# A change to a kernel

A Trainium2 kernel in raw Bass for eight cores. Each change is traced through the code before it is run; then its result is given, and at the end why.

## The inputs

From the reference program:

~~~python
D_MODEL = 1024
BATCH = 16
SEQ = 2048
DEPTH = 1
DEC_BATCH = 4
DEC_SEQ = 4096
PAST_LEN = 128
D_FF = 2816
CHUNK = 128
A_WIDTH = 512
A_GROUPS = 8
A_GROUP_DIM = A_WIDTH // A_GROUPS
B_HEADS = 4
HEAD_DIM = 64
B_QK = B_HEADS * 2 * HEAD_DIM
B_V = B_HEADS * 2 * HEAD_DIM
Q_BLOCK = 128
N_BUCKETS = 32
MAX_DISTANCE = 128
IN_COLS = 2 * A_WIDTH + 2 * B_QK + B_V + 2 * D_MODEL
EPS = 1e-6
kernel_name = "hybrid_sgu_diffattn_macaron_encoder"
def setup_inputs(seed: int = 0) -> dict:
    key = jax.random.key(seed)
    ks = iter(jax.random.split(key, 40))
    nrm = lambda shape, s: jax.random.normal(next(ks), shape, jnp.float32) * s
    gain = lambda shape: 1.0 + nrm(shape, 0.01)
    L = DEPTH
    return {
        "x_prompt": nrm((BATCH, SEQ, D_MODEL), 1.0),
        "x_sample": nrm((DEC_BATCH, DEC_SEQ, D_MODEL), 1.0),
        "rel_bias": nrm((N_BUCKETS, B_HEADS), 0.5),
        "ffn1_norm": gain((L, D_MODEL)),
        "ffn1_w_in": nrm((L, D_MODEL, 2 * D_FF), D_MODEL ** -0.5),
        "ffn1_w_out": nrm((L, D_FF, D_MODEL), D_FF ** -0.5),
        "mix_norm": gain((L, D_MODEL)),
        "w_in": nrm((L, D_MODEL, IN_COLS), D_MODEL ** -0.5),
        "gate_bias": nrm((L, 2 * D_MODEL), 0.02),
        "sgu_norm": gain((L, A_WIDTH)),
        "sgu_w": nrm((L, A_GROUPS, CHUNK, CHUNK), CHUNK ** -0.5),
        "sgu_b": 1.0 + nrm((L, A_GROUPS, CHUNK), 0.02),
        "q_norm": gain((L, HEAD_DIM)),
        "k_norm": gain((L, HEAD_DIM)),
        "lambda_q1": nrm((L, HEAD_DIM), 0.1),
        "lambda_k1": nrm((L, HEAD_DIM), 0.1),
        "lambda_q2": nrm((L, HEAD_DIM), 0.1),
        "lambda_k2": nrm((L, HEAD_DIM), 0.1),
        "diff_subln": gain((L, 2 * HEAD_DIM)),
        "w_proj_a": nrm((L, A_WIDTH, D_MODEL), A_WIDTH ** -0.5),
        "w_proj_b": nrm((L, B_V, D_MODEL), B_V ** -0.5),
        "w_out": nrm((L, D_MODEL, D_MODEL), D_MODEL ** -0.5),
        "ffn2_norm": gain((L, D_MODEL)),
        "ffn2_w_in": nrm((L, D_MODEL, 2 * D_FF), D_MODEL ** -0.5),
        "ffn2_w_out": nrm((L, D_FF, D_MODEL), D_FF ** -0.5),
        "final_norm": gain((L, D_MODEL)),
    }
~~~

## The kernel

This version passes the check below. Parts that the changes do not touch are left out, as marked.

~~~python
import math
import numpy as np
import concourse.bass as bass
import concourse.mybir as mybir
from concourse.bass_utils import run_bass_kernel_spmd
from contextlib import ExitStack
F32 = mybir.dt.float32
BF16 = mybir.dt.bfloat16
AF = mybir.ActivationFunctionType
ALU = mybir.AluOpType
AX = mybir.AxisListType
D = 1024
DFF = 2816
EPS = 1e-6
GELU_A = math.sqrt(0.044715)
GELU_C = math.sqrt(2.0 / math.pi)
LAMBDA_INIT = 0.8 - 0.6 * math.exp(0.0)
NTOK = 6144
ARENA_BYTES = 210944
MASK = -30000.0
class Op:
    __slots__ = ("eng", "fn", "deps", "is_dma", "ch", "ch_idx", "signaled", "tick")
    def __init__(self, eng, fn, is_dma=False, ch=None):
        self.eng = eng
        self.fn = fn
        self.deps = []
        self.is_dma = is_dma
        self.ch = ch
        self.ch_idx = 0
        self.signaled = False
        self.tick = 0
class Prog:
    ENGS = ["pe", "act", "dve", "pool", "sp"]
    def __init__(self, nc):
        self.nc = nc
        self.ops = {e: [] for e in self.ENGS}
        self.last_w = {}
        self.readers = {}
        self.ch_ops = {}
        self.extent = {}
        self.alias = {}
        self.touched = {}
    def place(self, name, lo, hi):
        assert name not in self.extent, name
        self.alias[name] = []
        for other, (a, b) in self.extent.items():
            if a < hi and lo < b:
                self.alias[name].append(other)
                self.alias[other].append(name)
        self.extent[name] = (lo, hi)
    def add(self, eng, fn, reads=(), writes=(), dma_ch=None):
# ... lines 52 to 97 left out
    def emit(self, stack):
        nc = self.nc
        esem = {}
        for e in self.ENGS:
            if e == "sp":
                continue
            esem[e] = stack.enter_context(nc.semaphore("S_" + e))
        chsem = {}
        for i, ch in enumerate(self.ch_ops):
            chsem[ch] = stack.enter_context(nc.semaphore("D%d" % i))
# ... lines 108 to 142 left out
        def _(eng):
            run("pe", eng)
        @block.scalar
        def _(eng):
            run("act", eng)
        @block.vector
        def _(eng):
            run("dve", eng)
        @block.gpsimd
        def _(eng):
            run("pool", eng)
        @block.sync
        def _(eng):
            run("sp", eng)
class Ring:
    def __init__(self, bufs, seq, fill):
        self.seq = seq
        self.fill = fill
        self.loaded = 0
        self.used = 0
        self.where = []
        for i in bufs:
            self._issue(i)
    def _issue(self, buf):
        if self.loaded < len(self.seq):
            self.fill(buf, self.seq[self.loaded])
            self.where.append(buf)
            self.loaded += 1
    def get(self, piece):
        assert self.seq[self.used] == piece, (self.seq[self.used], piece)
        buf = self.where[self.used]
        self.used += 1
        return buf
    def release(self, buf):
        self._issue(buf)
class Recorder:
    def __init__(self):
        self.seq = []
    def get(self, piece):
        self.seq.append(piece)
        return 0
    def release(self, buf):
        pass
class Task:
    __slots__ = ("w", "fn", "deps", "at")
    def __init__(self, w, fn, deps):
        self.w = w
        self.fn = fn
        self.deps = list(deps)
        self.at = None
    def ready(self, now):
        return all(d.at is not None and (lag is None or d.at + lag <= now) for d, lag in self.deps)
class Clock:
    def __init__(self):
        self.now = 0.0
class Filler:
    def __init__(self, tasks, steps, clock, step_us, least_us):
        self.tasks = list(tasks)
        self.total = sum(t.w for t in tasks)
        self.steps = steps
        self.done = 0.0
        self.clock = clock
        self.step_us = step_us
        self.least_us = least_us
# ... lines 207 to 246 left out
def build_program():
    nc = bass.Bass("TRN2", target_bir_lowering=False)
    st = ExitStack()
    H = {}
# ... lines 251 to 259 left out
    ]:
        H[name] = nc.dram_tensor(name, list(shape), F32, kind="ExternalInput")
    y = nc.dram_tensor("y", [NTOK, D], F32, kind="ExternalOutput")
    x1d = nc.dram_tensor("x1d", [NTOK, D], F32)
    x2d = nc.dram_tensor("x2d", [NTOK, D], F32)
    hTd = nc.dram_tensor("hTd", [12, 128, 4096], BF16)
    gscr = nc.dram_tensor("gscr", [4, 128, 512], F32)
    wscr = nc.dram_tensor("wscr", [37, 128, 4096], BF16)
    def bc(h, n, off=0):
        return bass.AP(h, off, [[0, 128], [1, n]])
    with st:
        P = Prog(nc)
        arena = st.enter_context(nc.sbuf_tensor("arena", [128, ARENA_BYTES // 2], BF16))
        PS = [st.enter_context(nc.psum_tensor("ps%d" % i, [128, 1024], F32)) for i in range(4)]
        class Alloc:
            def __init__(self, base, limit=ARENA_BYTES):
                self.off = base
                self.limit = limit
# ... lines 278 to 296 left out
        def A(*args, **kw):
            if not dry[0]:
                P.add(*args, **kw)
        def psbank(i):
            return PS[i // 2][:, (i % 2) * 512:(i % 2) * 512 + 512]
        def psbank_bf(i):
            return psbank(i).bitcast(BF16)
        fx = Alloc(0)
        idb = fx("idb", BF16, [128])
# ... lines 306 to 326 left out
        RBASE = fx.off
        TBASE = 96544
# ... lines 329 to 347 left out
        def act_of(slot):
            return (actT_lo, actT_hi)[slot // 11][:, slot % 11, :]
        def act_name(slot):
            return ("actTlo", "actThi")[slot // 11]
        tv = Alloc(RBASE)
        KT = tv("KT", BF16, [4, 4096])
        V = tv("V", BF16, [32, 4, 129])
        wvb_off = tv.off
        QT = [tv("QT%d" % i, BF16, [4, 512]) for i in range(2)]
        wvb = Alloc(wvb_off)("wvb", BF16, [4096])
        QS = [tv("QS%d" % i, BF16, [4, 512]) for i in range(2)]
        PT = [tv("PT%d" % i, BF16, [1024]) for i in range(3)]
# ... lines 360 to 370 left out
        AT = [tv("AT%d" % i, BF16, [4, 512]) for i in range(3)]
# ... lines 372 to 408 left out
        A("dve", lambda e: e.memset(mhalf, -0.5), writes=["mhalf"])
        def load_gcol(i, nm):
            A("sp", lambda e: e.dma_start(
                out=gcol[:, i, :], in_=H[nm].ap().rearrange("o (k p) -> p (o k)", p=128),
                allow_slow_non_contiguous=True), writes=[("gcol", i)], dma_ch=("gcol", i))
        load_gcol(0, "ffn1_norm")
        conv = []
        def conv_dma(piece, dst, src):
            i = len(conv)
            def go():
                A("pool", lambda e: e.dma_start(out=dst, in_=src), writes=[("wscr", piece, i)], dma_ch=("cv", i % 6))
                conv_of.setdefault(piece, []).append(("wscr", piece, i))
            conv.append(go)
        conv_of = {}
        Q_P, U_P, VA_P, WK_P, WV_P, OC_P, WO_P = 22, 23, 24, 25, 26, 27, 35
        def conv_ffn(h, base):
            win = h.ap().rearrange("(k p) c -> p k c", p=128)
            for pc in range(11):
                d = wscr.ap()[base + pc].rearrange("p (k c) -> p k c", k=8)
                conv_dma(base + pc, d[:, :, 0:256], win[:, :, pc * 256:(pc + 1) * 256])
                conv_dma(base + pc, d[:, :, 256:512], win[:, :, DFF + pc * 256:DFF + (pc + 1) * 256])
# ... lines 430 to 451 left out
        def convert(n):
            for _ in range(n):
                if conv_next[0] < len(conv):
                    conv[conv_next[0]]()
                    conv_next[0] += 1
        def wload(bufs, nm):
            def fill(i, piece):
                n = 3072 if OC_P <= piece < WO_P else 4096
                A("sp", lambda e: e.dma_start(out=bufs[i][:, 0:n], in_=wscr.ap()[piece][:, 0:n]), reads=list(conv_of[piece]),
                  writes=[nm + str(i)], dma_ch=(nm, i))
            return fill
        nblk = [0]
        def rows(t, b):
            return t.ap()[b * 128:(b + 1) * 128, :]
        def rms_of(src, src_res, n, scale, junk, junk_res, ss, rs, key):
            A("dve", lambda e: e.memset(ss, 0.0), writes=[key])
            A("act", lambda e: e.activation(out=junk, in_=src, func=AF.Square, scale=scale, accum_out=ss),
              reads=[src_res, key], writes=[key, junk_res])
            A("pool", lambda e: e.tensor_scalar(out=ss, in0=ss, scalar1=EPS, scalar2=None, op0=ALU.add),
              reads=[key], writes=[key])
            A("pool", lambda e: e.tensor_tensor(out=rs, in0=ss, in1=mhalf[:, 0:1], op=ALU.pow),
              reads=[key, "mhalf"], writes=[key])
        def norm_a(src, src_res, later=None):
            i = nblk[0]
            nblk[0] += 1
# ... lines 477 to 480 left out
            def scale():
                xn = f_xn[i % 2]
                A("act", lambda e: e.mul(out=xn, in_=src, mul=rs), reads=[src_res, key], writes=["f_xn%d" % (i % 2)])
# ... lines 484 to 487 left out
            return i
        def norm_b(i, gi, dst, dst_res):
            xn = f_xn[i % 2]
            bank = 6 + (i % 2)
            for k in range(8):
                A("pe", lambda e, k=k: e.transpose(out=psbank_bf(bank)[:, k * 128:(k + 1) * 128],
                                                   in_=xn[:, k * 128:(k + 1) * 128], identity=idb),
                  reads=["f_xn%d" % (i % 2), "idb"], writes=[("ps", bank)])
            A("dve", lambda e: e.tensor_tensor(
                out=dst, in0=psbank_bf(bank).rearrange("p (k t) -> p k t", k=8),
                in1=gcol[:, gi, :].unsqueeze(2).to_broadcast([128, 8, 128]), op=ALU.mult),
              reads=[("ps", bank), ("gcol", gi)], writes=[dst_res])
        xbn = [0]
        def x_load(src, b):
            i = xbn[0] % 3
            xbn[0] += 1
            A("sp", lambda e: e.dma_start(out=f_xb[i], in_=rows(src, b)),
              reads=[("x2", b)] if src is x2d else [], writes=["f_xb%d" % i], dma_ch=("xb", i))
            return i
        def ffn_stage(second, src, w_in_h, w_out_h, gi, base):
            wo_v = w_out_h.ap().rearrange("(k p) c -> p k c", p=128)
            def wout_load(q, n):
                A("pool", lambda e: e.dma_start(out=wout[:, 2 * q:2 * (q + n), :], in_=wo_v[:, 2 * q:2 * (q + n), :]),
                  writes=[("wout", i) for i in range(q, q + n)], dma_ch=("wout", q))
# ... lines 512 to 514 left out
            def fill(i, piece):
                if not direct[0]:
                    from_scratch(i, piece)
                    return
                direct[0] -= 1
                pc = piece - base
                w = fwin[i].rearrange("p (k c) -> p k c", k=8)
                for x in range(2):
                    A("pool", lambda e, x=x: e.dma_start(out=w[:, :, x * 256:(x + 1) * 256],
                                                         in_=win_v[:, :, x * DFF + pc * 256:x * DFF + (pc + 1) * 256]),
                      writes=["fwin%d" % i] if x == 0 else [("fwin%d" % i, 1)], dma_ch=("fwd", i, x))
            def keep(i, piece):
                A("sp", lambda e: e.dma_start(out=wscr.ap()[piece], in_=fwin[i]), reads=["fwin%d" % i, ("fwin%d" % i, 1)],
                  writes=[("wscr", piece, 0)], dma_ch=("fws", i))
                conv_of[piece] = [("wscr", piece, 0)]
# ... lines 530 to 535 left out
            def res_load(b):
                i = xrn[0] % 3
                xrn[0] += 1
                xr_of[b] = i
                A("sp", lambda e: e.dma_start(out=f_xr[i], in_=rows(src, b)),
                  reads=[("x2", b)] if second else [], writes=["f_xr%d" % i], dma_ch=("xr", i))
            def nload(b):
                loads[b] = x_load(src, b)
            def na(b, later=None):
                state[b] = norm_a(f_xb[loads[b]], "f_xb%d" % loads[b], later)
            def nb(b):
                c, j = b // 8, b % 8
                norm_b(state[b], gi, xnT[c % 2][:, :, j * 128:(j + 1) * 128], ("xnT%d" % (c % 2), j))
            def h_b(b, i):
                j = b % 4
                norm_b(i, 1, hst[:, :, j * 128:(j + 1) * 128], ("hst", j))
                if j == 3:
                    A("sp", lambda e: e.dma_start(out=hTd.ap()[b // 4], in_=hst.rearrange("p k t -> p (k t)")),
                      reads=[("hst", jj) for jj in range(4)], writes=[("hTd", b // 4)], dma_ch="hst")
# ... lines 555 to 579 left out
                    def do_na(b=b):
                        na(b)
                        if b + 3 < 8:
                            nload(b + 3)
# ... lines 584 to 590 left out
            def body(at_last=None):
# ... lines 592 to 594 left out
                for c in range(6):
                    for u in range(44):
# ... lines 597 to 645 left out
                        if u in (36, 38, 40):
                            res_load(8 * c + (u - 36) // 2)
                    if c == 5 and at_last is not None:
                        at_last()
                    for j in range(8):
# ... lines 651 to 653 left out
                        for half in range(2):
                            bank = 4 + half
                            for s in range(22):
                                A("pe", lambda e, s=s, j=j, half=half, bank=bank: e.matmul(
                                    out=psbank(bank), lhsT=act_of(s)[:, j * 128:(j + 1) * 128],
                                    rhs=wout[:, s, half * 512:(half + 1) * 512], start=(s == 0), stop=(s == 21)),
                                  reads=[(act_name(s), s, j // 4), ("wout", s // 2)], writes=[("ps", bank)])
                            A("dve", lambda e, half=half, bank=bank, xr=xr: e.scalar_tensor_tensor(
                                out=xr[:, half * 512:(half + 1) * 512], in0=psbank(bank), scalar=0.5,
                                in1=xr[:, half * 512:(half + 1) * 512], op0=ALU.mult, op1=ALU.add),
                              reads=[("ps", bank), xrres], writes=[xrres])
                        if not second:
# ... lines 666 to 670 left out
                        else:
# ... lines 672 to 675 left out
                            A("dve", lambda e, xr=xr, s=s: e.scalar_tensor_tensor(
                                out=xr, in0=xr, scalar=f_rs[:, s:s + 1], in1=gfin, op0=ALU.mult, op1=ALU.mult),
                              reads=[xrres, key, "gfin"], writes=[xrres])
                            A("sp", lambda e, b=b, xr=xr: e.dma_start(out=rows(y, b), in_=xr), reads=[xrres],
# ... lines 680 to 689 left out
        def fbank():
            fbn[0] += 1
            return banks[0][fbn[0] % len(banks[0])]
        def proj_mm(bank, hT, hres, j, w, wres):
            for k in range(8):
                A("pe", lambda e, k=k: e.matmul(out=psbank(bank), lhsT=hT[:, k, j * 128:(j + 1) * 128], rhs=w[:, k, :],
                                                start=(k == 0), stop=(k == 7)), reads=[hres, wres], writes=[("ps", bank)])
        rawn = [0]
        tpn = [0]
        def chain(stages, first=()):
            out = []
            for k, (w, fn, lag) in enumerate(stages):
                out.append(Task(w, fn, [(out[-1], lag)] if k else list(first)))
            return out
        def qk_chain(get, j, dsts, dst_res, gcolq, gres, swap, first=()):
            i = rawn[0]
            rawn[0] += 1
            raw, sq, qn, qs, k8 = t_raw[i % 3], t_sq[i % 2], t_qn[i % 2], t_qs[i % 2], t_k8[i % 4]
            rres, sres, nres, nsres, kres = ("t_raw%d" % (i % 3), "t_sq%d" % (i % 2), "t_qn%d" % (i % 2),
                                             "t_qs%d" % (i % 2), "t_k8%d" % (i % 4))
            def s0():
                hT, hres, w, wres = get()
                b = fbank()
                proj_mm(b, hT, hres, j, w, wres)
                A("dve", lambda e: e.tensor_copy(out=raw, in_=psbank(b)), reads=[("ps", b)], writes=[rres])
            def s0b():
                A("act", lambda e: e.activation(out=sq, in_=raw, func=AF.Square), reads=[rres], writes=[sres])
            def s1():
                A("dve", lambda e: e.reduce_sum(out=k8, in_=sq.rearrange("p (g d) -> p g d", g=8), axis=AX.X), reads=[sres],
                  writes=[kres])
                A("pool", lambda e: e.tensor_scalar(out=k8, in0=k8, scalar1=1.0 / 64, scalar2=EPS, op0=ALU.mult, op1=ALU.add),
                  reads=[kres], writes=[kres])
                A("pool", lambda e: e.tensor_tensor(out=k8, in0=k8, in1=mhalf, op=ALU.pow), reads=[kres, "mhalf"],
                  writes=[kres])
            def s2():
                r4 = raw.rearrange("p (h c d) -> p h c d", h=4, c=2)
                n4 = qn.rearrange("p (h c d) -> p h c d", h=4, c=2)
                k4 = k8.rearrange("p (h c) -> p h c", h=4)
                if swap == "all":
                    for c in range(2):
                        A("dve", lambda e, c=c: e.tensor_tensor(
                            out=n4[:, :, 1 - c, :], in0=r4[:, :, c, :], in1=k4[:, :, c].unsqueeze(2).to_broadcast([128, 4, 64]),
                            op=ALU.mult), reads=[rres, kres], writes=[nres])
                else:
                    A("dve", lambda e: e.tensor_tensor(
                        out=qn.rearrange("p (g d) -> p g d", g=8), in0=raw.rearrange("p (g d) -> p g d", g=8),
                        in1=k8.unsqueeze(2).to_broadcast([128, 8, 64]), op=ALU.mult), reads=[rres, kres], writes=[nres])
                if swap == "both":
                    s4 = qs.rearrange("p (h c d) -> p h c d", h=4, c=2)
                    for c in range(2):
                        A("dve", lambda e, c=c: e.tensor_copy(out=s4[:, :, 1 - c, :], in_=n4[:, :, c, :]), reads=[nres],
                          writes=[nsres])
            def s3():
                b = fbank()
                srcs = [(qn, nres)] + ([(qs, nsres)] if swap == "both" else [])
                for x, (src, res) in enumerate(srcs):
                    for h in range(4):
                        A("pe", lambda e, x=x, h=h, src=src: e.transpose(
                            out=psbank_bf(b)[:, x * 512 + h * 128:x * 512 + (h + 1) * 128],
                            in_=src[:, h * 128:(h + 1) * 128], identity=idb), reads=[res, "idb"], writes=[("ps", b)])
                for x, (dst, res) in enumerate(zip(dsts, dst_res)):
                    A("dve", lambda e, x=x, dst=dst: e.tensor_scalar(
                        out=dst, in0=psbank_bf(b)[:, x * 512:(x + 1) * 512].rearrange("p (h t) -> p h t", h=4),
                        scalar1=gcolq, scalar2=None, op0=ALU.mult), reads=[("ps", b)] + gres, writes=[res])
            ch = chain([(1.73, s0, 0), (0.0, s0b, 3.5), (0.0, s1, 2.0), (0.0, s2, 3.5),
                        (0.5 if swap == "both" else 0.25, s3, 2.5)], first)
            for back, mine, theirs in ((3, 0, 3), (2, 1, 2), (2, 3, 4), (4, 2, 3)):
                if i >= back:
                    ch[mine].deps.append((qk_done[i - back][theirs], None))
            qk_done.append(ch)
            return ch
        seqs = {}
        qk_done = []
        uv_done = []
        mrings = {}
        def mix_begin():
            def hfill(i, t):
                A("sp", lambda e: e.dma_start(out=thT[i].rearrange("p k t -> p (k t)"), in_=hTd.ap()[t]),
                  reads=[("hTd", t)], writes=["thT%d" % i], dma_ch=("thT", i))
            mrings["h"] = Ring(range(2), seqs["h"], hfill)
            mrings["w"] = Ring([0], seqs["w"], wload(wp, "wp"))
            A("sp", lambda e: e.dma_start(out=wvb, in_=wscr.ap()[WV_P]), reads=list(conv_of[WV_P]), writes=["wvb"],
              dma_ch="wvb")
        def mix_stage(record):
            dry[0] = record
            clock = Clock()
            fbn[0] = rawn[0] = 0
            qk_done.clear()
            uv_done.clear()
            if record:
                wring, hring = Recorder(), Recorder()
            else:
                hring, wring = mrings["h"], mrings["w"]
                wring.release(1)
                wring.release(2)
            A("dve", lambda e: e.memset(V[:, :, :, 128:129], 1.0), writes=[("V", b) for b in range(32)])
            def kv_tasks(t0, nt):
                cell = {}
                tasks = []
                last = None
                for t in range(nt):
                    for j in range(4):
                        kb = 4 * t + j
                        def get(t=t, j=j, kb=kb):
                            if kb == 0:
                                cell["wk"] = wring.get(WK_P)
                            if j == 0:
                                cell["h"] = hring.get(t0 + t)
                            i = cell["h"]
                            return thT[i], "thT%d" % i, wp[cell["wk"]].rearrange("p (k c) -> p k c", k=8), "wp%d" % cell["wk"]
                        def v_part(t=t, j=j, kb=kb):
                            if t0 == 0:
                                wv, wvres = wvb, "wvb"
                            else:
                                if kb == 0:
                                    cell["wv"] = wring.get(WV_P)
                                wv, wvres = wp[cell["wv"]], "wp%d" % cell["wv"]
                            i = cell["h"]
                            bank = fbank()
                            proj_mm(bank, thT[i], "thT%d" % i, j, wv.rearrange("p (k c) -> p k c", k=8), wvres)
                            A("act", lambda e: e.copy(out=V[:, kb, :, 0:128], in_=psbank(bank).rearrange("p (h d) -> p h d", h=4)),
                              reads=[("ps", bank)], writes=[("V", kb)])
                            if j == 3:
                                hring.release(i)
                            if kb == 4 * nt - 1:
                                wring.release(cell["wk"])
                                if t0:
                                    wring.release(cell["wv"])
                        ch = qk_chain(get, j, [KT[:, :, kb * 128:(kb + 1) * 128]], [("KT", kb)], gk[:, 0:1],
                                      [("gk", 0), ("gk", 1)], "all" if kb % 2 else "none", [(last, 0)] if last else [])
                        v = Task(1.73, v_part, [(ch[0], 0)])
                        last = v
                        tasks += [ch[0], v] + ch[1:]
                return tasks
            def pre_tasks(t, uv_first=()):
                cell = {}
                p = t % 2
                def get():
                    if "h" not in cell:
                        cell["h"] = hring.get(t) if t else 0
                    if "q" not in cell:
                        cell["q"] = wring.get(Q_P)
                    hT, hres = (thT[cell["h"]], "thT%d" % cell["h"]) if t else (hb0, "hb0")
                    return hT, hres, wp[cell["q"]].rearrange("p (k c) -> p k c", k=8), "wp%d" % cell["q"]
                tasks = []
                last = []
                for j in range(4):
                    ch = qk_chain(get, j, [QT[p][:, :, j * 128:(j + 1) * 128], QS[p][:, :, j * 128:(j + 1) * 128]],
                                  [("QT%d" % p, j), ("QS%d" % p, j)], gq[:, 0:1], [("gq", 0), ("gq", 1)], "both", last)
                    tasks += ch
                    last = [(ch[0], 0)]
# ... lines 841 to 848 left out
                def end():
                    wring.release(cell["u"])
                    wring.release(cell["v"])
                    if t:
                        hring.release(cell["h"])
# ... lines 854 to 857 left out
                return tasks[:nq], tasks[nq:], end
            def uv_chain(cell, t, j, first):
                p = t % 3
                xg, xres = t_xg[j % 2], "t_xg%d" % (j % 2)
                ab, ares = t_A[j % 2], "t_A%d" % (j % 2)
                vs, vres = t_vs[:, j:j + 1], ("t_vs", j)
                def mm(which, half):
                    hT, hres = (thT[cell["h"]], "thT%d" % cell["h"]) if t else (hb0, "hb0")
                    if j == 0:
                        cell[which] = wring.get(U_P if which == "u" else VA_P)
                    w = wp[cell[which]].rearrange("p (k c) -> p k c", k=8)
                    b = fbank()
                    proj_mm(b, hT, hres, j, w, "wp%d" % cell[which])
                    A("dve", lambda e: e.tensor_copy(out=xg[:, half * 512:(half + 1) * 512], in_=psbank(b)), reads=[("ps", b)],
                      writes=[xres])
                def a1():
                    A("act", lambda e: e.activation(out=t_sw, in_=xg, func=AF.Square, scale=GELU_A), reads=[xres],
                      writes=["t_sw"])
                def d1():
                    A("dve", lambda e: e.scalar_tensor_tensor(out=t_sw, in0=t_sw, scalar=1.0, in1=xg, op0=ALU.add,
                                                              op1=ALU.mult), reads=["t_sw", xres], writes=["t_sw"])
                def a2():
                    A("act", lambda e: e.activation(out=t_sw, in_=t_sw, func=AF.Tanh, scale=GELU_C), reads=["t_sw"],
                      writes=["t_sw"])
                def d2():
                    A("dve", lambda e: e.scalar_tensor_tensor(out=xg, in0=t_sw, scalar=1.0, in1=xg, op0=ALU.add,
                                                              op1=ALU.mult), reads=["t_sw", xres], writes=[xres])
                    A("dve", lambda e: e.memset(vs, 0.0), writes=[vres])
                def a3():
                    A("act", lambda e: e.activation(out=t_vn, in_=xg[:, 512:1024], func=AF.Square,
                                                    scale=0.5 / math.sqrt(512.0), accum_out=vs),
                      reads=[xres, vres], writes=[vres, "t_vn"])
                    A("pool", lambda e: e.tensor_scalar(out=vs, in0=vs, scalar1=EPS, scalar2=None, op0=ALU.add),
                      reads=[vres], writes=[vres])
                    A("pool", lambda e: e.tensor_tensor(out=vs, in0=vs, in1=mhalf[:, 0:1], op=ALU.pow),
                      reads=[vres, "mhalf"], writes=[vres])
                def d3():
                    A("dve", lambda e: e.scalar_tensor_tensor(out=t_vn, in0=xg[:, 512:1024], scalar=vs, in1=gsgu,
                                                              op0=ALU.mult, op1=ALU.mult),
                      reads=[xres, vres, "gsgu"], writes=["t_vn"])
                def p1():
                    b = fbank()
                    for g in range(8):
                        A("pe", lambda e, g=g: e.matmul(out=psbank(b)[:, g * 64:(g + 1) * 64], lhsT=wsT[:, g, :],
                                                        rhs=t_vn[:, g * 64:(g + 1) * 64], start=True, stop=True),
                          reads=["t_vn", "wsT"], writes=[("ps", b)])
                    A("dve", lambda e: e.tensor_tensor(out=t_s1.rearrange("p (g d) -> p g d", g=8),
                                                       in0=psbank(b).rearrange("p (g d) -> p g d", g=8),
                                                       in1=bsT.unsqueeze(2).to_broadcast([128, 8, 64]), op=ALU.add),
                      reads=[("ps", b), "bsT"], writes=["t_s1"])
                    A("dve", lambda e: e.scalar_tensor_tensor(out=ab, in0=xg[:, 0:512], scalar=0.5, in1=t_s1, op0=ALU.mult,
                                                              op1=ALU.mult), reads=["t_s1", xres], writes=[ares])
                def p2():
                    b = fbank()
                    for c in range(4):
                        A("pe", lambda e, c=c: e.transpose(out=psbank_bf(b)[:, c * 128:(c + 1) * 128],
                                                           in_=ab[:, c * 128:(c + 1) * 128], identity=idb),
                          reads=[ares, "idb"], writes=[("ps", b)])
                    A("act", lambda e: e.copy(out=AT[p][:, :, j * 128:(j + 1) * 128],
                                              in_=psbank_bf(b)[:, 0:512].rearrange("p (c t) -> p c t", c=4)),
                      reads=[("ps", b)], writes=[("AT%d" % p, j)])
# ... lines 919 to 926 left out
            def post_tasks(t, done_o, end):
# ... lines 928 to 930 left out
                def bo(j):
                    b = fbank()
                    for c in range(4):
                        A("pe", lambda e, c=c: e.transpose(out=psbank_bf(b)[:, c * 128:(c + 1) * 128],
                                                           in_=obn[:, j, c * 128:(c + 1) * 128], identity=idb),
                          reads=[("obn", c), "idb"], writes=[("ps", b)])
                    A("act", lambda e: e.copy(out=boT[:, :, j * 128:(j + 1) * 128],
                                              in_=psbank_bf(b)[:, 0:512].rearrange("p (c t) -> p c t", c=4)),
                      reads=[("ps", b)], writes=[("boT", j)])
# ... lines 940 to 957 left out
                def branch(oc, which):
# ... lines 959 to 967 left out
                    A("dve", lambda e: e.scalar_tensor_tensor(out=tt[oc % 2], in0=tt[oc % 2], scalar=1.0, in1=psbank(b),
                                                              op0=ALU.add, op1=ALU.mult),
                      reads=[("ps", b), tres + str(oc % 2)], writes=[tres + str(oc % 2)])
                    if which == 1:
# ... lines 972 to 977 left out
                def xload(j):
                    A("sp", lambda e: e.dma_start(out=t_xh[j % 2], in_=rows(x1d, 4 * t + j)),
                      reads=[("x1", 4 * t + j)], writes=["t_xh%d" % (j % 2)], dma_ch=("xh", j % 2))
                def wo(j, half):
# ... lines 982 to 987 left out
                    for k in range(8):
                        A("pe", lambda e, k=k: e.matmul(out=psbank(b), lhsT=mT[:, k, j * 128:(j + 1) * 128], rhs=w[:, k, :],
                                                        start=(k == 0), stop=(k == 7)), reads=[wres, ("mT", k)],
                          writes=[("ps", b)])
                    A("dve", lambda e: e.scalar_tensor_tensor(
                        out=xh[:, half * 512:(half + 1) * 512], in0=psbank(b), scalar=0.5,
                        in1=xh[:, half * 512:(half + 1) * 512], op0=ALU.mult, op1=ALU.add),
                      reads=[("ps", b), xres], writes=[xres])
                    if half == 1:
# ... lines 997 to 1028 left out
            bo_of = [[]]
            def attention(t0, nt, before):
                npair = 2 * nt
                its = [(t, h, c, pr) for t in range(nt) for h in range(4) for c in range(2) for pr in range(npair)]
                per_tile = 8 * npair
                info = {}
                later = []
                combined = [None]
                def qk(i):
                    t, h, c, pr = its[i]
                    n = itn[0]
                    itn[0] += 1
                    pi, slot = n % 2, n % 3
                    q, qs = QT[(t0 + t) % 2], QS[(t0 + t) % 2]
                    qn = "QT%d" % ((t0 + t) % 2), "QS%d" % ((t0 + t) % 2)
                    bands = []
                    for x in range(2):
                        kb = 2 * pr + x
                        d = kb - 4 * t
                        side = "neg" if d <= 1 else "pos"
                        i0, i1 = max(0, d - 1), min(3, d + 1)
                        band = None
                        if i0 <= i1:
                            sc0 = 128 * (1 - (d - i0))
                            nb = 128 * (i1 - i0 + 1)
                            band = (128 * i0, nb, side, sc0)
                        bands.append(band)
                        rw = (c if x == 0 else 1 - c) * 64
                        bank = 2 * pi + x
                        A("pe", lambda e, x=x, kb=kb, rw=rw, bank=bank, band=band: e.matmul(
                            out=psbank(bank), lhsT=KT[rw:rw + 64, h, kb * 128:(kb + 1) * 128],
                            rhs=(q, qs)[x][rw:rw + 64, h, :], start=True, stop=(band is None)),
                          reads=[("KT", kb)] + [(qn[x], j) for j in range(4)], writes=[("ps", bank)])
                    for x, band in enumerate(bands):
                        if band is None:
                            continue
                        c0, nb, side, sc0 = band
                        bank = 2 * pi + x
                        for part in ("hi", "lo"):
                            A("pe", lambda e, part=part, bank=bank, c0=c0, nb=nb, side=side, sc0=sc0: e.matmul(
                                out=psbank(bank)[:, c0:c0 + nb], lhsT=idb, rhs=strips[(side, part)][:, h, sc0:sc0 + nb],
                                start=False, stop=(part == "lo")),
                              reads=["idb", "strip_" + side + part], writes=[("ps", bank)])
                    far = 2 * pr - 4 * t <= 1
                    cross = nt == 8 and (2 * pr) // 16 != t // 4
                    bt, br = (((cpos, "cpos"), (cneg, "cneg")), ((cposm, "cposm"), (cnegm, "cnegm")))[cross][far]
                    A("act", lambda e: e.activation(out=PT[slot], in_=PS[pi][:, :], func=AF.Exp, bias=bt[:, h:h + 1]),
                      reads=[("ps", 2 * pi), ("ps", 2 * pi + 1), br], writes=["PT%d" % slot])
                    info[i] = slot
                def pv(i):
                    t, h, c, pr = its[i]
                    slot = info.pop(i)
                    for x in range(2):
                        kb = 2 * pr + x
                        for qb in range(4):
                            bank = 4 if qb < 3 else 5
                            oc = (qb % 3) * 129
                            A("pe", lambda e, x=x, kb=kb, qb=qb, bank=bank, oc=oc: e.matmul(
                                out=psbank(bank)[:, oc:oc + 129], lhsT=PT[slot][:, x * 512 + qb * 128:x * 512 + (qb + 1) * 128],
                                rhs=V[:, kb, h, :], start=(kb == 0 and qb % 3 == 0), stop=(kb == 2 * npair - 1),
                                skip_group_check=True), reads=["PT%d" % slot, ("V", kb)], writes=[("ps", bank)])
                    if pr == npair - 1:
                        ov = o_sb[:, c].rearrange("p q d -> p (q d)")
                        A("dve", lambda e: e.tensor_copy(out=ov[:, 0:387], in_=psbank(4)[:, 0:387]), reads=[("ps", 4)],
                          writes=[("o_sb", c)])
                        A("dve", lambda e: e.tensor_copy(out=ov[:, 387:516], in_=psbank(5)[:, 0:129]), reads=[("ps", 5)],
                          writes=[("o_sb", c)])
                        if c == 1:
                            later.extend(combine(h))
                def combine(h):
                    os = [("o_sb", 0), ("o_sb", 1)]
                    def c1():
                        A("dve", lambda e: e.reciprocal(out=t_r8.rearrange("p (c q) -> p c q", c=2), in_=o_sb[:, :, :, 128]),
                          reads=os, writes=["t_r8"])
                        A("dve", lambda e: e.tensor_scalar(out=t_r8[:, 4:8], in0=t_r8[:, 4:8], scalar1=nlam[:, 0:1],
                                                           scalar2=None, op0=ALU.mult), reads=["t_r8", "nlam"],
                          writes=["t_r8"])
                        A("dve", lambda e: e.tensor_tensor(out=t_o, in0=o_sb[:, 0, :, 0:128],
                                                           in1=t_r8[:, 0:4].unsqueeze(2).to_broadcast([128, 4, 128]),
                                                           op=ALU.mult), reads=os + ["t_r8"], writes=["t_o"])
                    def c2():
                        for qb in range(4):
                            A("dve", lambda e, qb=qb: e.scalar_tensor_tensor(
                                out=t_o[:, qb, :], in0=o_sb[:, 1, qb, 0:128], scalar=t_r8[:, 4 + qb:5 + qb], in1=t_o[:, qb, :],
                                op0=ALU.mult, op1=ALU.add), reads=os + ["t_r8", "t_o"], writes=["t_o"])
                    def c3():
                        A("dve", lambda e: e.tensor_tensor(out=t_osq, in0=t_o, in1=t_o, op=ALU.mult), reads=["t_o"],
                          writes=["t_osq"])
                        A("dve", lambda e: e.reduce_sum(out=t_os[:, 0:4], in_=t_osq, axis=AX.X), reads=["t_osq"],
                          writes=["t_os"])
                        A("pool", lambda e: e.tensor_scalar(out=t_os[:, 0:4], in0=t_os[:, 0:4], scalar1=1.0 / 128, scalar2=EPS,
                                                            op0=ALU.mult, op1=ALU.add), reads=["t_os"], writes=["t_os"])
                        A("pool", lambda e: e.tensor_tensor(out=t_os[:, 4:8], in0=t_os[:, 0:4], in1=mhalf[:, 0:4], op=ALU.pow),
                          reads=["t_os", "mhalf"], writes=["t_os"])
                    def c4():
                        assert h or all(tk.at is not None for tk in bo_of[0])
                        for qb in range(4):
                            A("dve", lambda e, qb=qb: e.scalar_tensor_tensor(
                                out=obn[:, qb, h * 128:(h + 1) * 128], in0=t_o[:, qb, :], scalar=t_os[:, 4 + qb:5 + qb],
                                in1=gsub, op0=ALU.mult, op1=ALU.mult), reads=["t_os", "t_o", "gsub"], writes=[("obn", h)])
                    return [c1, c2, c3, lambda: None, c4]
                banks[0] = filler_banks
                qk(0)
                qk(1)
                for t in range(nt):
                    tasks = []
                    last = []
                    post = []
                    if t == 0:
                        tasks = list(before)
                    if t + 1 < nt:
                        qt, uv, end = pre_tasks(t0 + t + 1)
                        tasks += qt + uv
                        last = [(end, 0)]
                    if t > 0:
                        done_o = Task(0.0, lambda: None, [])
                        post = post_tasks(t0 + t - 1, [(done_o, 1.0)], last)
                        combined[0] = done_o
                    elif t0 > 0:
                        post = post_tasks(t0 - 1, [], last)
                    bo_of[0] = post[:4]
                    filler = Filler(post[:4] + tasks + post[4:], per_tile - 6 if post else per_tile // 3,
                                    clock, 0.9, 1.15)
                    for s in range(per_tile):
                        i = t * per_tile + s
                        if i + 2 < len(its):
                            qk(i + 2)
                        pv(i)
                        if later:
                            later.pop(0)()
                        if combined[0] is not None and s >= 2 and not later:
                            combined[0].at = clock.now
                            combined[0] = None
                        filler.step(s, its[i][3] == npair - 1)
                    assert not filler.tasks, len(filler.tasks)
                while later:
                    later.pop(0)()
# ... lines 1166 to 1176 left out
            qt, uv, end = pre_tasks(4)
            n = len(kv) * 7 // 8
            qt[0].deps.append((kv[n - 6], None))
            run_tasks(kv[:n] + qt + kv[n:], clock)
# ... lines 1181 to 1187 left out
        pn = [0]
        def pload(out, src, res, slow=False):
            pn[0] += 1
            A("sp", lambda e: e.dma_start(out=out, in_=src, allow_slow_non_contiguous=slow), writes=[res],
              dma_ch=("par", pn[0]))
        def small_loads():
# ... lines 1194 to 1198 left out
            pload(parc, H["par"].ap(), "parc")
            for i, nm in enumerate(("lambda_q1", "lambda_k1", "lambda_q2", "lambda_k2")):
                pload(s_l[:, i, :], bc(H[nm], 64), ("s_l", i))
            pload(gsgu, bc(H["sgu_norm"], 512), "gsgu")
            pload(gsub, bc(H["diff_subln"], 128), "gsub")
            for half in range(2):
                pload(gq[half * 64:(half + 1) * 64, :], H["q_norm"].ap().rearrange("o d -> d o"), ("gq", half))
                pload(gk[half * 64:(half + 1) * 64, :], H["k_norm"].ap().rearrange("o d -> d o"), ("gk", half))
            pload(bsT, H["sgu_b"].ap().rearrange("g t -> t g"), "bsT", True)
            pload(gbias, H["gate_bias"].ap().rearrange("o (k p) -> p (o k)", p=128), "gbias", True)
            load_gcol(1, "mix_norm")
            load_gcol(2, "ffn2_norm")
        def small_rb():
            for h in range(4):
                A("dve", lambda e, h=h: e.memset(s_rbB[0:32, h, :], 0.0), writes=[("s_rbB", h)])
                A("dve", lambda e, h=h: e.tensor_scalar(out=s_rbB[0:32, h, :], in0=s_rbB[0:32, h, :], scalar1=s_rb[0:32, h:h + 1],
                                                        scalar2=None, op0=ALU.add),
                  reads=["s_rb", ("s_rbB", h)], writes=[("s_rbB", h)])
            A("dve", lambda e: e.tensor_copy(out=s_wb, in_=s_w), reads=["s_w"], writes=["s_wb"])
# ... lines 1218 to 1276 left out
    half = 16
# ... lines 1278 to 1298 left out
_CACHE = {}
# ... lines 1300 to 1330 left out
    res = run_bass_kernel_spmd(_CACHE["nc"], in_maps, core_ids=list(range(8)))
# ... lines 1332 to 1344 left out
~~~

## The check

Each version is built for the chip and then run in the instruction-level simulator with its race detector on. The run must end, and the outputs must be finite and agree with the reference within bounds. A version can fail by a data race, a semaphore race, a deadlock, NaN or inf, wrong values, a read of memory that it has not written, or a refusal by the build. The simulator fills memory that was never written with NaN and refuses most reads of bytes that still belong to an earlier tile.

## Change 1, to the kernel above

~~~diff
--- before.py
+++ after.py
@@ -722,37 +722,22 @@
                 A("pool", lambda e: e.tensor_tensor(out=k8, in0=k8, in1=mhalf, op=ALU.pow), reads=[kres, "mhalf"],
                   writes=[kres])
             def s2():
-                r4 = raw.rearrange("p (h c d) -> p h c d", h=4, c=2)
-                n4 = qn.rearrange("p (h c d) -> p h c d", h=4, c=2)
-                k4 = k8.rearrange("p (h c) -> p h c", h=4)
-                if swap == "all":
-                    for c in range(2):
-                        A("dve", lambda e, c=c: e.tensor_tensor(
-                            out=n4[:, :, 1 - c, :], in0=r4[:, :, c, :], in1=k4[:, :, c].unsqueeze(2).to_broadcast([128, 4, 64]),
-                            op=ALU.mult), reads=[rres, kres], writes=[nres])
-                else:
-                    A("dve", lambda e: e.tensor_tensor(
-                        out=qn.rearrange("p (g d) -> p g d", g=8), in0=raw.rearrange("p (g d) -> p g d", g=8),
-                        in1=k8.unsqueeze(2).to_broadcast([128, 8, 64]), op=ALU.mult), reads=[rres, kres], writes=[nres])
-                if swap == "both":
-                    s4 = qs.rearrange("p (h c d) -> p h c d", h=4, c=2)
-                    for c in range(2):
-                        A("dve", lambda e, c=c: e.tensor_copy(out=s4[:, :, 1 - c, :], in_=n4[:, :, c, :]), reads=[nres],
-                          writes=[nsres])
+                A("dve", lambda e: e.tensor_tensor(
+                    out=qn.rearrange("p (g d) -> p g d", g=8), in0=raw.rearrange("p (g d) -> p g d", g=8),
+                    in1=k8.unsqueeze(2).to_broadcast([128, 8, 64]), op=ALU.mult), reads=[rres, kres], writes=[nres])
             def s3():
                 b = fbank()
-                srcs = [(qn, nres)] + ([(qs, nsres)] if swap == "both" else [])
-                for x, (src, res) in enumerate(srcs):
-                    for h in range(4):
-                        A("pe", lambda e, x=x, h=h, src=src: e.transpose(
-                            out=psbank_bf(b)[:, x * 512 + h * 128:x * 512 + (h + 1) * 128],
-                            in_=src[:, h * 128:(h + 1) * 128], identity=idb), reads=[res, "idb"], writes=[("ps", b)])
+                for h in range(4):
+                    A("pe", lambda e, h=h: e.transpose(out=psbank_bf(b)[:, h * 128:(h + 1) * 128],
+                                                       in_=qn[:, h * 128:(h + 1) * 128], identity=idb),
+                      reads=[nres, "idb"], writes=[("ps", b)])
                 for x, (dst, res) in enumerate(zip(dsts, dst_res)):
-                    A("dve", lambda e, x=x, dst=dst: e.tensor_scalar(
-                        out=dst, in0=psbank_bf(b)[:, x * 512:(x + 1) * 512].rearrange("p (h t) -> p h t", h=4),
-                        scalar1=gcolq, scalar2=None, op0=ALU.mult), reads=[("ps", b)] + gres, writes=[res])
+                    r0, r1 = (64 * x, 64 * x + 64) if len(dsts) == 2 else (0, 128)
+                    A("dve", lambda e, dst=dst, r0=r0, r1=r1: e.tensor_scalar(
+                        out=dst[r0:r1], in0=psbank_bf(b)[r0:r1, 0:512].rearrange("p (h t) -> p h t", h=4),
+                        scalar1=gcolq[r0:r1], scalar2=None, op0=ALU.mult), reads=[("ps", b)] + gres, writes=[res])
             ch = chain([(1.73, s0, 0), (0.0, s0b, 3.5), (0.0, s1, 2.0), (0.0, s2, 3.5),
-                        (0.5 if swap == "both" else 0.25, s3, 2.5)], first)
+                        (0.25, s3, 2.5)], first)
             for back, mine, theirs in ((3, 0, 3), (2, 1, 2), (2, 3, 4), (4, 2, 3)):
                 if i >= back:
                     ch[mine].deps.append((qk_done[i - back][theirs], None))
@@ -1053,12 +1038,12 @@
                             nb = 128 * (i1 - i0 + 1)
                             band = (128 * i0, nb, side, sc0)
                         bands.append(band)
-                        rw = (c if x == 0 else 1 - c) * 64
                         bank = 2 * pi + x
-                        A("pe", lambda e, x=x, kb=kb, rw=rw, bank=bank, band=band: e.matmul(
-                            out=psbank(bank), lhsT=KT[rw:rw + 64, h, kb * 128:(kb + 1) * 128],
-                            rhs=(q, qs)[x][rw:rw + 64, h, :], start=True, stop=(band is None)),
-                          reads=[("KT", kb)] + [(qn[x], j) for j in range(4)], writes=[("ps", bank)])
+                        z = (q, qs)[c]
+                        A("pe", lambda e, kb=kb, bank=bank, band=band, z=z: e.matmul(
+                            out=psbank(bank), lhsT=KT[:, h, kb * 128:(kb + 1) * 128],
+                            rhs=z[:, h, :], start=True, stop=(band is None)),
+                          reads=[("KT", kb), (qn[c], "z")] + [(qn[c], j) for j in range(4)], writes=[("ps", bank)])
                     for x, band in enumerate(bands):
                         if band is None:
                             continue
@@ -1128,6 +1113,11 @@
                                 in1=gsub, op0=ALU.mult, op1=ALU.mult), reads=["t_os", "t_o", "gsub"], writes=[("obn", h)])
                     return [c1, c2, c3, lambda: None, c4]
                 banks[0] = filler_banks
+                if t0 == 0:
+                    for i in range(2):
+                        for half, buf, nm in ((1, QT[i], "QT%d" % i), (0, QS[i], "QS%d" % i)):
+                            A("dve", lambda e, half=half, buf=buf: e.memset(buf[64 * half:64 * half + 64], 0.0),
+                              writes=[(nm, "z")])
                 qk(0)
                 qk(1)
                 for t in range(nt):
~~~

### Trace

1. The diff, hunk by hunk.
 - `s2`: the `swap` branches go. One `tensor_tensor` writes all of `qn` as eight groups of 64; `t_qs` is no longer written.
 - `s3`: four transposes into `psbank_bf(b)[:, 0:512]`. With two destinations, destination 0 gets partitions 0 to 63 and destination 1 gets 64 to 127; with one destination, all 128.
 - `chain`: the weight of `s3` is 0.25 for every chain.
 - `qk`: `rw` goes; lhsT is all 128 rows of `KT`, rhs is `(q, qs)[c]` on all 128 rows. The reads gain `(qn[c], "z")`.
 - `attention`: when `t0 == 0`, four DVE memsets zero `QT[i][64:128]` and `QS[i][0:64]`, under `("QT0","z")` and its siblings.

2. What the transposed block holds. `qn` is 512 columns in the order h, c, d, with h=4, c=2, d=64. Transpose h takes columns `h*128:(h+1)*128`, so its output partition is `c*64 + d`. Partitions 0 to 63 are c=0 and 64 to 127 are c=1, each at columns `h*128 + token`. The destination slice `[..., j*128:(j+1)*128]` has shape [128, 4, 128], and the rearranged bank slice `"p (h t) -> p h t"` matches it. After row slicing both are [64, 4, 128], and `gcolq[r0:r1]` is [64, 1]. The shapes agree.

3. Does the score still pair the right halves? Take c=0: `z = QT`, rows 0 to 63 hold q of component 0 and rows 64 to 127 hold zeros. `KT` rows 0 to 63 hold component 0 of the key for every kb, because no chain swaps any more. The 128-row contraction gives q0·k0 plus 0·k1. For c=1, `z = QS`: rows 64 to 127 hold component 1 and the rest is zero, so the sum is q1·k1. An odd kb formerly had swapped rows, which the old `rw = 1 - c` and the swapped `QS` matched. All three uses of that layout changed together: `s2`, the destinations, and `qk`. The argument "all" still passed by `kv_tasks` has no reader left in `qk_chain`. A mixed layout is ruled out.

4. Key chains: `dsts` is one slice, so `(r0, r1) = (0, 128)` and every `KT` row is written. The memset lines do not touch `KT`. The zero rows meet finite keys, so the product cannot become NaN from the `KT` side.

5. Who writes the idle halves before the first read? The four memsets stand in program order before `qk(0)`. `half=1` with `QT[i]` gives `buf[64:128]`, and `half=0` with `QS[i]` gives `buf[0:64]`. `s3` writes the complements: `QT` 0:64 and `QS` 64:128. The lambda binds `half` and `buf` as defaults and `nm` is evaluated at the call, so late binding cannot send all four to one buffer. Both ring buffers of both names are covered before tile 0 reads index 0 and tile 1 reads index 1.

6. Is the zero ordered before the PE read? The matmul lists `(qn[c], "z")`, and c picks the same name as `z`. For c=0 that is `"QT0"` or `"QT1"`, with `nm` spelled the same way. The write is DVE and the read PE, so a recorded dependency joins them. `add` and `emit`, which make the wait, are left out; named keys of this form, such as `("QT0", j)`, carry other dependencies. The data halves are covered by `[(qn[c], j) for j in range(4)]`.

7. Can a memset strike data already in place? `QT0` for tile 0 may be written before `attention` is called. Its rows are 0:64, while the memset covers 64:128; `QS0` mirrors this. The same engine issues both and no byte is shared.

8. The aliased buffer. `wvb = Alloc(wvb_off)("wvb", BF16, [4096])` starts where `QT[0]` starts. `wvb` takes 8192 bytes, and each `QT` takes 4·512·2 = 4096, so `wvb` lies over exactly `QT0` and `QT1`. The memset of `QT1` now comes at the start of `attention`, earlier than the first chain write to `QT1`. Could a V projection still be reading `wvb`? Those reads are in `kv_tasks` with `t0 == 0`. Tile 0 has `npair = 8`, so its first eight steps need every `KT` and `V` block up to kb=15, and the key and value tasks must be issued before the call. The calling lines are left out. Issued reads can still be in flight, but `place` records the overlap of `QT1` with `wvb` in `alias`, which exists to make such a write wait. How `add` uses it is in left-out lines. `wvb` is loaded only in `mix_begin`, so it does not return over the zeros.

9. Do the zeros survive until `t0 == 4`? No memset is issued there. Tiles 4 to 11 reuse `QT[t % 2]` and `QS[t % 2]`. Every query chain has two destinations, so each write stays in its own half. Sequence 2 takes its value weights from `wring` (`if t0 == 0: wv, wvres = wvb`), not from `wvb`. `QS` lies after the two `QT` buffers, beyond the end of `wvb`. No printed writer touches the idle halves between tiles 0 and 11; some placements are left out. Middle trip: tile 6 rewrites `QT0` rows 0:64 once the reads of tile 4 under `("QT0", j)` are recorded; rows 64:128 are still the first memset.

10. Operand legality. The `s3` DVE instruction reads PSUM at start partition 0 or 64, writes SBUF at the same start, and its pointer scalar starts there too. PSUM bf16 reads are allowed at element alignment by the Trainium skill's PSUM page; the write goes to SBUF. The memsets start at partition 0 or 64 in SBUF. The matmul is K=128, M=128, N=512 with a one-bank fp32 output. `start=True` covers the whole bank, and the band matmuls add with `start=False` as before.

11. Transpose columns. Four transposes fill bf16 columns 0 to 511 of the bank, and both destination copies read only 0:512 on their rows. The old columns 512 to 1023 have no reader. All 128 partitions are written before either read, through `("ps", b)`.

12. Ring distances. `qn` uses i % 2, and `(2, 3, 4)` makes `s2` of i follow `s3` of i-2, which now reads only `qn`. `raw` uses i % 3 with `(3, 0, 3)`. `sq` and `k8` are unchanged. Dropping `qs` removes one writer and one reader together.

13. Scheduling. The query chains of a tile lose 4·0.25 = 1.0 of weight. Might `assert not filler.tasks` or the order in `Ring.get` break? Through the last call of `attention` the recording pass and the emitting pass run the same tasks with the same weights, with `fbn`, `rawn` and the clock reset, so the recorded sequences match there. Less work for the same number of steps makes the leftover assertion no tighter by weight; `Filler.step` is left out, so this remains a small risk.

14. Forecast. The layout is consistent across writer and reader, and the zeros precede every use. The riskiest access is the early memset of `QT1` over `wvb`, closed on the printed lines by the overlap that `place` records and by the V tasks preceding `attention`. No certain fault was found; a pass is expected.

Verdict before the run: it passes the check (chance of passing: 88 in 100).

### Result

The version passed the check. It also gave the right result on a Trainium2 chip.

## Why change 1 passed

A near version failed with a data race:

~~~text
RaceCondition: Serialization hazard (Pool instruction with Q7 core 4 writing SBUF partitions 64-79 then Pool instruction with Q7 core 0 writing SBUF partitions 64-79): the earlier instruction is Pool instruction #334 and engine Pool is only synchronized with Pool instructions through #333 when the current instruction issues; two Q7 cores both reading, or both writing, the same 16 SBUF partitions at the same time can corrupt data and hang the Pool engine (seen on trn2 hardware). Make the Pool engine wait for the earlier instruction's completion before it issues the current one.
Earlier instruction:
[cut]
~~~

From that version to this one:

~~~diff
--- before.py
+++ after.py
@@ -1117,5 +1117,5 @@
                     for i in range(2):
                         for half, buf, nm in ((1, QT[i], "QT%d" % i), (0, QS[i], "QS%d" % i)):
-                            A("pool", lambda e, half=half, buf=buf: e.memset(buf[64 * half:64 * half + 64], 0.0),
+                            A("dve", lambda e, half=half, buf=buf: e.memset(buf[64 * half:64 * half + 64], 0.0),
                               writes=[(nm, "z")])
                 qk(0)
~~~

The score keeps its value because writer and reader change layout together. `s3` puts component 0 in `QT` rows 0:64 and component 1 in `QS` rows 64:128, and `z = (q, qs)[c]` is contracted over all 128 rows of an unswapped `KT`. The product is right only if the idle halves are zero. The memsets under `(nm, "z")` precede `qk(0)`, and the matmul reads `(qn[c], "z")`.

The easiest place to break was the engine of those memsets. They cover `buf[64 * half:64 * half + 64]`, so they alternate start 64 and start 0. The near version differs only in issuing them with `A("pool", ...)`. Its message names a Pool instruction whose core 4 writes partitions 64-79, then one whose core 0 writes 64-79. Cores are counted from the operand's start: core 0 serves 64-79 in a memset starting at 64, while core 4 serves them in an instruction starting at 0. Nothing made Pool wait for #334. The cut message does not name the source lines; the earlier instruction is likely a Pool operation on all 128 partitions (such as a `pow`) and the later one a memset with `half=1`. The rule comes from the message. `A("dve", ...)` takes these writes off the Q7 cores; other Pool operands printed here give no start-64 slice.

The trace in hindsight. Steps 2, 3, 5 and 6 decided it: layout, idle halves and the `"z"` dependency. Step 10 passed the memsets as legal at "partition 0 or 64" but did not say why the engine mattered, which is what the near version shows.

Step 4's "every `KT` row is written" and step 8's sizes recount correctly (8192 = 2·4096 bytes). 

Steps 6, 8, 9 and 13 rested partly on left-out lines (`add`, `emit`, the call of `attention`, some placements, `Filler.step`). The pass settles, for the simulator, the wait between `wvb` reads and the `QT1` memset, the survival of the zeros, and the leftover assertion; the right result on a chip was also reported.

To carry over. When a change adds writes to partition halves, check the engine as well as the bytes: on Pool, an instruction that writes all 128 partitions and a following one that writes from partition 64 give the same 16 partitions to different Q7 cores, and need a completion wait or an explicit drain between them; two that cover 0:64 and 64:128 share no partitions.
